# A change to a kernel

A Trainium2 kernel in raw Bass. Each change is traced through the code before it is run; then its result is given, and at the end why.

## The inputs

From the reference program:

~~~python
D_MODEL = 1024
BATCH = 1
SEQ = 128
DEPTH = 2
DEC_BATCH = 1
DEC_SEQ = 512
PAST_LEN = 128
GRID_W = 64
N_SSM_LAYERS = (DEPTH + 1) // 2
N_ATTN_LAYERS = DEPTH // 2
EPS = 1e-6
F_FLOOR = 1e-30
SSD_D_INNER = D_MODEL
SSD_HEAD_DIM = 64
SSD_HEADS = SSD_D_INNER // SSD_HEAD_DIM
SSD_GROUPS = 2
SSD_HPG = SSD_HEADS // SSD_GROUPS
SSD_STATE = 128
SSD_XBC = SSD_D_INNER + 2 * SSD_GROUPS * SSD_STATE
SSD_CONV = 3
SSD_CHUNK = 128
HG_D = D_MODEL
HG_HEAD_DIM = 128
HG_HEADS = HG_D // HG_HEAD_DIM
HG_CHUNK = 32
SSM_IN = SSD_D_INNER + SSD_XBC + 2 * SSD_HEADS + 5 * HG_D
ATTN_HEADS = 16
ATTN_KV_HEADS = 4
ATTN_GROUP = ATTN_HEADS // ATTN_KV_HEADS
ATTN_HEAD_DIM = D_MODEL // ATTN_HEADS
ATTN_IN = (ATTN_HEADS + 2 * ATTN_KV_HEADS) * ATTN_HEAD_DIM
ATTN_BLOCK = 128
ROPE_THETA = 10000.0
FFN_DIM = 2816
FFN_CONV = 3
kernel_name = 'hybrid_ssd_hgrn2_gqa_diffusion_step'
~~~

The reference program's inputs, by name, type and shape:

~~~text
x_prompt: float32 [1, 128, 1024]
x_sample: float32 [1, 512, 1024]
cache_k: float32 [1, 1, 4, 128, 64]
cache_v: float32 [1, 1, 4, 128, 64]
state_ssd: float32 [1, 1, 2, 16, 64, 128]
state_hgrn: float32 [1, 1, 2, 8, 128, 128]
c: float32 [1, 1024]
c_ctx: float32 [1024]
ada_w: float32 [2, 1024, 6144]
ada_b: float32 [2, 6144]
norm_g: float32 [2, 4, 1024]
ssm_w_in: float32 [1, 1024, 7712]
ssd_conv_w: float32 [1, 3, 1536]
ssd_conv_b: float32 [1, 1536]
ssd_dt_bias: float32 [1, 2, 16]
ssd_a_log: float32 [1, 2, 16]
ssd_d: float32 [1, 16]
ssd_norm_g: float32 [1, 1024]
hg_lb_logits: float32 [2, 1, 1024]
hg_norm_g: float32 [1, 1024]
ssm_w_out: float32 [1, 2048, 1024]
attn_w_qkv: float32 [1, 1024, 1536]
attn_q_norm: float32 [1, 64]
attn_k_norm: float32 [1, 64]
attn_w_out: float32 [1, 1024, 1024]
ffn_w_up: float32 [2, 1024, 5632]
ffn_conv_w: float32 [2, 3, 5632]
ffn_conv_b: float32 [2, 5632]
ffn_w_down: float32 [2, 2816, 1024]
~~~

## The kernel

This version passes the check below. Parts that the changes do not touch are left out, as marked.

~~~python
from contextlib import ExitStack
import numpy as np
import concourse.bass as bass
from concourse import mybir
F32 = mybir.dt.float32
F32R = mybir.dt.float32r
U8 = mybir.dt.uint8
ALU = mybir.AluOpType
ACT = mybir.ActivationFunctionType
AX_X = mybir.AxisListType.X
P = 128
D_MODEL = 1024
KT = D_MODEL // P
SAMPLE, PROMPT = 512, 128
NT = SAMPLE + PROMPT
HALF = NT // 2
SEQS = ((0, SAMPLE, 1), (SAMPLE, NT, 0))
# ... lines 18 to 24 left out
LEVELS = 7
# ... lines 26 to 34 left out
ADA_RING = 2
N_ADA = 2 * 6 * KT
ADA_W = 2 * D_MODEL
ADA_ROUNDS = N_ADA * P // ADA_W
ADA_BIG = KT - ADA_RING
CP = NT + 1
UP = NT + 3
_SMALL = [("cond", KT * 2), ("ada_b", N_ADA), ("norm_g", 2 * 4 * KT), ("sconv_w", 3 * 12), ("sconv_b", 12),
          ("fconv_w", 2 * 3 * 44), ("fconv_b", 2 * 44), ("ssd_g", KT), ("hg_g", KT), ("ssd_d", KT),
          ("lb", 2 * KT), ("q_g", 1), ("k_g", 1), ("dt_b", 32), ("a_log", 32)]
SMALL = {}
# ... lines 46 to 51 left out
def plan():
# ... lines 53 to 63 left out
    def ffn(layer):
        done = 0
        for p, ks in enumerate(FFN_PARTS):
            while done < min(ks.stop + 1, FFN_T):
                full("gate", (layer, done))
                full("val", (layer, done))
                done += 1
            part(f"ffn{layer}", p)
# ... lines 72 to 100 left out
TILES, N_SLOTS = plan()
LAST_TILE = {}
for _t, (_k, _i, _kts) in enumerate(TILES):
    for _s, _, _ in _kts:
        LAST_TILE[_s] = _t
MID_SLOTS = [_s for _s in range(N_SLOTS) if TILES[LAST_TILE[_s]][2][-1][0] != _s]
MID_COUNT = {_s: _n + 1 for _n, _s in enumerate(MID_SLOTS)}
FIRST_OF = {}
for _t, (_k, _i, _kts) in enumerate(TILES):
    FIRST_OF.setdefault(_k, _t)
    FIRST_OF.setdefault((_k, _i[0] if isinstance(_i, tuple) else _i), _t)
    FIRST_OF.setdefault((_k, _i), _t)
# ... lines 113 to 118 stand in the diff
    if s < S_LATE:
        return s - W_EARLY if s >= W_EARLY else None
    n = s - S_LATE
    x = W_LATE - W_EARLY
    return None if n < x else S_LATE - 1 if n == x else S_LATE - 2 if n == x + 1 else s - W_LATE
def prep_plan():
    at, now = {}, T_OG + KT - 2
    for s in range(S_LATE, N_SLOTS):
        before = slot_before(s)
# ... lines 128 to 158 left out
N_ADALN0, N_HG, N_SSD, N_QK = 0, 1, 9, 10
# ... lines 160 to 175 left out
def hybrid_step(nc, x, x_tok, cond_small, consts, masks8, rope, s_ssd, s_hg, cache_k, cache_v, wstream, wada,
                y_out, k_out, v_out, ssd_out, hg_out):
    yssd_dram = nc.dram_tensor("yssd_scratch", [P, KT * NT], F32).ap()
    with ExitStack() as ctx:
        def sb(name, shape, dt=F32, stack=ctx):
            return stack.enter_context(nc.sbuf_tensor(name, shape, dt))
        def sem(name):
            return ctx.enter_context(nc.semaphore(name))
# ... lines 184 to 191 left out
        hh = sb("hh", [P, KT, NT], F32R)
        with ExitStack() as ph:
            av = sb("av", [P, TT, KV_HEADS * HD], F32, ph)
        hl = sb("hl", [P, KT, NT], F32R)
        ybuf = sb("ybuf", [P, KT, NT])
        sq = sb("sq", [P, 2, NT + 2])
        rtb = sb("rtb", [P, 2 * NT])
        rt, rb = rtb[:, 0:NT], rtb[:, NT:2 * NT]
        ygs = rtb[:, 0:D_MODEL]
        with ExitStack() as ph:
            _ = sb("wk01", [P, 2, NT + 4], F32, ph)
            hg6 = sb("hg6", [P, 2, NT + 4], F32R, ph)
        wk = sb("wk", [P, 4, NT + 4])
        cm = sb("cm", [P, 8, P])
        m8 = sb("m8", [P, 2 * LEVELS * 64 + P], U8)
        small = sb("small", [P, N_SMALL])
        mod = sb("mod", [P, N_ADA, 2])
        condT = sb("condT", [P, KT, 32])
        scal = sb("scal", [P, 6, KT, 2])
# ... lines 211 to 215 left out
        wkf = flat(wk[:])
        junk = flat(sq[:])[:, 0:D_MODEL]
        gbc = adaring[:].rearrange("p (c n) -> p c n", c=2)
        def par(name, a=None, b=None):
            lo, hi = SMALL[name]
            return small[:, lo:hi] if a is None else small[:, lo + a:lo + (a + 1 if b is None else b)]
# ... lines 222 to 253 left out
        tps = [tp, flat(sq[:])[:, 0:2 * HG_SET * P].rearrange("p (d h t) -> p d h t", d=2, h=HG_SET)]
        qp = wk[:, 0:2, 0:HG_SET * P].rearrange("p d (h t) -> p d h t", h=HG_SET)
        ktok = wk[:, 2:4, 0:HG_SET * P].rearrange("p d (h t) -> p d h t", h=HG_SET)
        mask_in = ybuf[:, 0:2].rearrange("p f t -> p (f t)")[:, 0:2 * LEVELS * 64 + P]
        sfin, xw = sq[:, 0, 0:512], sq[:, 1, 0:512]
        heads4 = lambda a: a.rearrange("p d (h t) -> p d h t", h=4)
        egs = [eg, heads4(wk[:, 2:4, 0:512])]
        ecs = [ec, heads4(sq[:, :, 0:512])]
        xds = [[xd[:, 0], xd[:, 1]], [rt[:, 0:512], rb[:, 0:512]]]
        cbms = [[cbm[:, 0], cbm[:, 1]], [rt[:, 512:NT], rb[:, 512:NT]]]
        xk = sb("xk", [P, TT, D_MODEL])
        xT = flat(xk[:]).rearrange("p (f t) -> p f t", f=KT)
        with ExitStack() as ph:
            adabig = sb("adabig", [P, ADA_BIG, ADA_W], F32, ph)
# ... lines 268 to 279 left out
        def pr(p, par):
            i = 2 * (p % 4) + par
            return wk[:, i, 0:NT] if i < 4 else sq[:, i - 4, 0:NT] if i < 6 else (rt, rb)[i - 6]
# ... lines 283 to 304 left out
            return pg[:, 1, 512:1024] if d else ps[:, 3, :]
        def ada_slot(n):
            if n < ADA_BIG:
                return adabig[:, n]
            return adaring[:] if n % 2 == 0 else ybuf[:, 4:8].rearrange("p f t -> p (f t)")[:, 0:ADA_W]
        def ada_row_of(r):
            return rb[:, 0:512] if r else ybuf[:, 3, 0:512]
# ... lines 312 to 317 stand in the diff
        ada_loaded = [sem(f"ada_loaded{i}") for i in range(ADA_RING)]
        whi_ready = sem("whi_ready")
        wlo_ready = sem("wlo_ready")
        part_used = sem("part_used")
        tile_ready = sem("tile_ready")
        tile_free = [sem(f"tile_free{i}") for i in range(2)]
        cond_ready = sem("cond_ready")
        cond_zero = sem("cond_zero")
# ... lines 326 to 328 left out
        mod_ready = sem("mod_ready")
# ... lines 330 to 334 left out
        adabig_loaded = [sem(f"adabig_loaded{i}") for i in range(ADA_BIG)]
        rt_ready = sem("rt_ready")
        r_ready = sem("r_ready")
        t_ready = sem("t_ready")
        aff_ready = sem("aff_ready")
        h_ready = sem("h_ready")
# ... lines 341 to 434 left out
        def modulated(eng, i):
            eng.wait_ge(mod_ready, -(-i // (2 * KT)))
# ... lines 437 to 453 left out
        def key_swap(r):
            return 2 * (r // 2), slice(r % 2 * HALF, (r % 2 + 1) * HALF)
# ... lines 456 to 471 left out
        def diagonal_bank(d):
            return pg[:, 0, 0:512] if d else ps[:, 0, :]
        def mod_at(layer, part, ft, c):
            i = (layer * 6 + part) * KT + ft
            return mod[:, i, c:c + 1]
        @block.sync
# ... lines 478 to 485 stand in the diff
                    return
                if n >= KT:
                    sp.wait_ge(ada_step_done, n - ADA_RING + 1)
                if n == 2 * KT + 1:
                    sp.wait_ge(yssd_out, 32)
                sp.dma_start(ada_slot(n), wada[n]).then_inc(ada_loaded[n % ADA_RING], 16)
            def load_w(s):
                if s >= RING:
                    sp.wait_ge(wlo_ready, s - RING + 1)
# ... lines 495 to 502 stand in the diff
                load_w(s)
                for n in ada_steps(s - 2):
                    load_ada(n)
            for tt in range(TT):
                sp.wait_ge(x_ready, 3 * TT + tt + 1)
                sp.dma_start(y_out[:, tt], xk[:, tt]).then_inc(y_written, 16)
            sp.wait_ge(y_written, 16 * TT)
        @block.tensor
        def _(pe):
            def ada_step(n):
                r, k = divmod(n, KT)
                w = ada_slot(n)
                if n < ADA_BIG:
                    pe.wait_ge(adabig_loaded[n], 16)
                else:
                    pe.wait_ge(ada_loaded[n % ADA_RING], 16 * ((n - ADA_BIG) // ADA_RING + 1))
                if k == 0 and r:
                    if r == 1:
                        pe.wait_ge(rt_ready, 1)
                    if r >= 3:
                        pe.wait_ge(mod_ready, r - 1)
# ... lines 524 to 537 left out
            def gemm(t, h_base=None, steps=None):
                kind, _, kts = TILES[t]
                out = tile_of(t)
                first, end = steps or (0, len(kts))
                if t >= 2 and first == 0:
                    pe.wait_ge(tile_free[t % 2], t // 2)
                for n, (s, pos, k) in list(enumerate(kts))[first:end]:
                    if n == first:
                        pe.wait_ge(wlo_ready, s + 1)
                    if h_base is not None:
                        pe.wait_ge(h_ready, h_base + k + 1)
                    for m, (a, w) in enumerate(((hh, whi), (hl, whi), (hh, wlo))):
                        for half in range(2):
                            last = nc.tensor.matmul(out[:, half], w[:, s % 2, pos, :],
                                                    a[:, k, half * HALF:(half + 1) * HALF],
                                                    start=n == 0 and m == 0, stop=n == len(kts) - 1 and m == 2)
                if end < len(kts):
                    return
                last.then_inc(tile_ready, 1)
                for n in ada_steps(t):
                    ada_step(n)
                if t in ADA_TURNS:
                    ada_turn(ADA_TURNS[t])
            def norm(n, which=ONES):
# ... lines 562 to 566 left out
                for i in range(count):
                    if n in POOLED:
                        src = rt
                    else:
                        pe.wait_ge(sq_ready, NORM_BASE[n] + i + 1)
                        src = sq[:, (NORM_BASE[n] + i) % 2]
                    for half in range(2):
                        last = nc.tensor.matmul(pn[:, half], cm[:, which, :], src[:, half * HALF:(half + 1) * HALF],
# ... lines 575 to 582 left out
            def turn(n, t, src):
                pe.wait_ge(tile_free[t % 2], t // 2 + 1)
                if n:
                    pe.wait_ge(vt_done, n)
                bank = ps[:, 0:2].rearrange("p a b -> p (a b)")
                for tt in range(TT):
                    last = nc.tensor.transpose(bank[:, tt * P:(tt + 1) * P], src[:, tt * P:(tt + 1) * P],
                                               cm[:, IDENT, :])
                last.then_inc(vt_ready, 1)
            def ssd(g, z1):
# ... lines 593 to 595 left out
                tok = lambda t: slice(t * P, (t + 1) * P)
# ... lines 597 to 607 left out
                pe.wait_ge(mod_ready, 2)
                for n, (d, t) in enumerate(SSD_STATES):
# ... lines 610 to 617 left out
                    while a < b:
                        c = min(b, (a // KT + 1) * KT)
                        gemm(z1 + a // KT, steps=(a % KT, a % KT + c - a))
# ... lines 621 to 642 left out
                for n, (t, q) in enumerate(SSD_UNITS):
# ... lines 644 to 650 left out
                    for h in range(4):
                        o = ps[64 * (h % 2):64 * (h % 2) + 64, 3, (h // 2) * P:(h // 2 + 1) * P]
                        hp = slice((4 * q + h) * SSD_P, (4 * q + h + 1) * SSD_P)
# ... lines 654 to 661 left out
            def hgrn(g):
# ... lines 663 to 677 left out
                for p, pair in enumerate(HG_PAIRS):
                    np_ = g * len(HG_PAIRS) + p
                    tok = [slice(t * P, (t + 1) * P) for t in pair]
# ... lines 681 to 733 left out
            def up(t, a, b, need=0):
# ... lines 735 to 740 left out
                hi, lo = split_pair(s)
                half = a // HALF
                out = tile_of(t)[:, half, a - half * HALF:b - half * HALF]
                for k in range(KT):
                    for m, (h, w) in enumerate(((hh, hi), (hl, hi), (hh, lo))):
# ... lines 746 to 752 left out
            def operands(stage, k):
                if stage == "out":
                    if k < KT:
                        return (*hg_pair(k), hg_ready, k + 1)
                    return hh[:, k - KT], hl[:, k - KT], hs_ready2, k - KT + 1
                if stage == "aout":
                    return hh[:, k], hl[:, k], as_ready, k + 1
                gi = (FFN_T if stage == "ffn1" else 0) + k
                return gh[:, gi % G_RING], gl[:, gi % G_RING], g_ready, gi + 1
            def mat(t):
                _, (stage, p, tt), kts = TILES[t]
# ... lines 764 to 767 left out
                tok = slice(tt * P, (tt + 1) * P)
# ... lines 769 to 771 left out
                for i, ch in order:
                    s, _, k = kts[i]
# ... lines 774 to 777 left out
                    hi, lo = split_pair(s)
                    for m, (a, w) in enumerate(((a_hi, hi), (a_hi, lo), (a_lo, hi))):
# ... lines 780 to 790 left out
            def turned_over(n, tt):
# ... lines 792 to 796 left out
                for ft in range(KT):
                    last = nc.tensor.transpose(ps[:, 2 * (q % 2) + ft // 4, ft % 4 * P:(ft % 4 + 1) * P],
                                               yt[:, tt, ft * P:(ft + 1) * P], cm[:, IDENT, :])
                last.then_inc(tp_ready, 1)
            def gates(n):
# ... lines 802 to 806 left out
                for c in range(2):
                    for ft in range(KT):
                        last = nc.tensor.transpose(ps[:, 2 * c + ft // 4, ft % 4 * P:(ft % 4 + 1) * P],
                                                   scal[:, 1, ft, c:c + 1].broadcast_to([P, P]), cm[:, IDENT, :])
# ... lines 811 to 819 left out
            def stage(name):
                for t in STAGE_TILES[name]:
                    if TILES[t][0] == "mat":
                        mat(t)
                        if name == "out" and t == FIRST_OF["mat"] + TT:
                            norm(N_SSD)
                    elif TILES[t][1][1] == 0:
                        if TILES[t][0] == "gate":
# ... lines 828 to 834 stand in the diff
                ada_step(n)
# ... lines 836 to 845 stand in the diff
            pe.wait_ge(att_zero, 1)
            pe.wait_ge(yu_done, 2 * len(SSD_UNITS))
            for g in range(2):
                for i in range(16):
                    gemm(t)
                    if i == 13 and g:
                        pe.wait_ge(o_done[1], len(HG_PAIRS))
                    if i > 12:
                        turn(4 * g + i - 12, t - 1, wk[:, (i - 13) % 2])
                    t += 1
                turn(4 * g + 4, t - 1, wk[:, 1])
                pe.wait_ge(vt_done, 4 * g + 5)
                pe.wait_ge(mod_ready, 4 + 2 * g)
                hgrn(g)
            for h in range(KT):
                gemm(t)
# ... lines 862 to 896 left out
            for i in range(2):
                turn(9 + i, FIRST_OF["av"] + i, wk[:, 2 + i])
# ... lines 899 to 923 left out
            def att_turn(p, k):
# ... lines 925 to 928 left out
                _, by_act, by_dve = att_count(p, k)
# ... lines 930 to 937 left out
            def att_pv(p, late):
# ... lines 939 to 942 left out
                _, by_act, by_dve = att_count(p + 1)
# ... lines 944 to 975 left out
        def _(act):
            chain = [0]
            prepped = [0]
            def link(ins):
                chain[0] += 1
                ins.then_inc(ach, 1)
                act.wait_ge(ach, chain[0])
            def cast(s):
                act.wait_ge(w_loaded[s % RING], 16 * (s // RING + 1))
                before = slot_before(s)
                if before in MID_COUNT:
                    act.wait_ge(part_used, MID_COUNT[before])
                elif before is not None:
                    act.wait_ge(tile_ready, LAST_TILE[before] + 1)
                nc.scalar.copy(split_pair(s)[0], flat(ring[:, s % RING])).then_inc(whi_ready, 1)
            def prep(t):
                upto = min(TILES[t][2][-1][0] + 2, S_LATE)
                for s in range(prepped[0], upto):
                    cast(s)
                prepped[0] = max(prepped[0], upto)
            def preps(t):
                for s in PREP_AT.get(t, []):
                    cast(s)
            def squares(n, src, waits, width=D_MODEL, tiles=None):
                for i in tiles or range(NORMS[n]):
                    c = NORM_BASE[n] + i
                    waits(i)
                    if c >= 2:
                        m = max(m for m in range(len(NORMS)) if NORM_BASE[m] <= c - 2)
                        if m in POOLED:
                            act.wait_ge(ac_ready, ac_count(c - 1))
                        else:
                            act.wait_ge(nsum_ready, ns_count(m) + c - 1 - NORM_BASE[m])
                    nc.scalar.activation(sq[:, c % 2, 0:NT], src(i), ACT.Square,
                                         scale=float(width) ** -0.5).then_inc(sq_ready, 1)
            def root(n):
                act.wait_ge(nsum_ready, ns_count(n + 1))
# ... lines 1013 to 1030 stand in the diff
                    act.wait_ge(ada_turned, r)
                nc.scalar.copy(ada_row_of(r), ada_bank(r)).then_inc(ada_row, 1)
            def arrived(t):
                if t in ADA_TURNS:
                    ada_copy(ADA_TURNS[t])
                act.wait_ge(tile_ready, t + 1)
            def conv_in(t, n):
# ... lines 1038 to 1041 left out
                nc.scalar.copy(wk[:, n % 2, 1:HALF + 1], a)
                nc.scalar.copy(wk[:, n % 2, HALF + 1:SAMPLE + 1], b[:, 0:SAMPLE - HALF])
                nc.scalar.copy(wk[:, n % 2, SAMPLE + 2:UP - 1], b[:, SAMPLE - HALF:]).then_inc(tile_free[t % 2], 1)
            def evac(t, dst, func=ACT.Copy, scale=1.0):
                arrived(t)
                nc.scalar.activation(two(dst), tile_of(t), func, scale=scale).then_inc(tile_free[t % 2], 1)
# ... lines 1048 to 1054 left out
            def ssd(g, z1):
# ... lines 1056 to 1058 left out
                for i in range(4):
                    if i == 0:
                        act.wait_ge(conv_done, 6 * (g + 1))
                    last = nc.scalar.activation(ybuf[:, 4 * g + i], xsT[:, i], ACT.Copy,
                                                scale=par("ssd_d", 4 * g + i))
# ... lines 1064 to 1071 left out
                for i in range(1, 4):
                    evac(z1 + i - 1, zs[:, i], ACT.Silu)
                    if i < 3:
                        prep(z1 + i)
                def step_sizes(n, d):
# ... lines 1077 to 1079 left out
                    for h in range(4):
                        c = d * 16 + HPG * g + 4 * q + h
                        last = nc.scalar.activation(rah[:, d, h], cm[:, (LE, GE)[d], :], ACT.Copy,
                                                    scale=adth[:, t, c:c + 1].bitcast(F32))
# ... lines 1084 to 1134 left out
            def stats(n, tt):
# ... lines 1136 to 1140 left out
                nc.scalar.activation(ss[:, q, 1:2], ss[:, q, 0:1], ACT.Sqrt, bias=EPS,
                                     scale=1.0 / D_MODEL).then_inc(std_ready, 1)
            def stats_x(n, tt):
# ... lines 1144 to 1147 left out
                nc.scalar.activation(ss[:, q, 3:4], ss[:, q, 2:3], ACT.Sqrt, bias=EPS,
                                     scale=1.0 / D_MODEL).then_inc(std2_ready, 1)
            def modulate(n, tt, b):
                q = n * TT + tt
                layer, which = ((0, 1), (1, 0), (1, 1))[n]
# ... lines 1153 to 1156 left out
                for ft in range(4 * b, 4 * b + 4):
                    o = q % 2 * D_MODEL + ft * P
                    last = nc.scalar.activation(wkf[:, o:o + P],
                                                ps[:, 2 * (q % 2) + ft // 4, ft % 4 * P:(ft % 4 + 1) * P],
                                                ACT.Identity, scale=scal[:, 0, ft, c:c + 1],
                                                bias=mod_at(layer, 3 * which, ft, c))
# ... lines 1163 to 1171 left out
            def up_tile(t):
                kind, (layer, k), _ = TILES[t]
                n = 12 + layer * 2 * FFN_T + 2 * k + (kind == "val")
                conv_in(t, n)
                if kind == "gate":
                    act.wait_ge(conv_ready, n + 1)
                    gi = layer * FFN_T + k
                    if gi:
                        act.wait_ge(g_ready, gi)
                    nc.scalar.activation(sq[:, 0, 0:CP], wk[:, 2 + n % 2, 0:CP], ACT.Silu).then_inc(conv_done, 1)
            def stage(name):
                n = TURN[name]
                for t in STAGE_TILES[name]:
                    kind, i, _ = TILES[t]
# ... lines 1186 to 1189 left out
                    _, p, tt = i
# ... lines 1191 to 1206 left out
                    modulate(n, TT - 1, 0)
            def ssd_norm(i):
                if i < 4:
                    squares(N_SSD, lambda f: xT[:, f], lambda f: act.wait_ge(yssd_in, 16) if f == 0 else None,
                            tiles=[2 * i, 2 * i + 1])
                if i == TT + 1:
                    root(N_SSD)
# ... lines 1214 to 1234 stand in the diff
                    nc.scalar.activation(eal[:], par("a_log"), ACT.Exp)
                    link(nc.scalar.activation(dtw[:, 2], dtw[:, 1], ACT.Exp, scale=-1.0))
                    nc.scalar.activation(dtw[:, 1], dtw[:, 2], ACT.Ln, bias=1.0).then_inc(dt_log, 1)
                    t += 1
                for i in range(6):
                    prep(t)
                    if n == 6:
# ... lines 1242 to 1245 left out
                    a, b = conv_cols(wk[:, 2 + n % 2])
# ... lines 1247 to 1250 left out
                prep(t)
# ... lines 1252 to 1254 left out
                prep(t + 1)
                ssd(g, t + 1)
                t += 4
            for g in range(2):
# ... lines 1259 to 1261 left out
                for i in range(4):
                    prep(t)
# ... lines 1264 to 1267 left out
                for d in range(2):
                    for i in range(4):
                        prep(t)
                        arrived(t)
                        nc.scalar.activation(two(fg[:, d, i]), tile_of(t), ACT.Sigmoid)
                        nc.scalar.activation(two(kg[:, d, i]), tile_of(t), ACT.Sigmoid,
                                             scale=-1.0).then_inc(tile_free[t % 2], 1)
                        t += 1
                for i in range(4):
                    prep(t)
                    if i >= 2:
                        act.wait_ge(vt_ready, 4 * g + i)
                    evac(t, wk[:, i % 2, 0:NT])
# ... lines 1281 to 1288 left out
            for h in range(KT):
                prep(t)
                preps(t)
                squares(N_HG + h, lambda i, h=h: ybuf[:, h], lambda i: None, width=P)
                if h >= 2:
                    act.wait_ge(og_done, h - 1)
                evac(t, wk[:, h % 2, 0:NT], ACT.Silu)
# ... lines 1296 to 1302 left out
            act.wait_ge(mod_ready, ADA_ROUNDS)
# ... lines 1304 to 1306 left out
            for i in range(N_HEAD_TILES + 2):
                t = t0 + i
                preps(t)
                if i < N_HEAD_TILES:
                    dst = head_tile(i)
                    evac(t, dst)
                    squares(N_QK + i, lambda _, dst=dst: dst, lambda _, t=t: act.wait_ge(*nt(t)), width=HD)
                else:
                    evac(t, wk[:, 2 + i - N_HEAD_TILES, 0:NT])
                if 1 <= i <= N_HEAD_TILES:
                    root(N_QK + i - 1)
                if 4 <= i < 4 + 2 * K_TILES:
# ... lines 1319 to 1321 left out
                    link(nc.scalar.copy(ak[HD:P, k + 1, toks], ak[HD:P, k, toks]))
# ... lines 1323 to 1330 left out
            def att_exp(p, par):
# ... lines 1332 to 1336 left out
                nc.scalar.activation(pr(p, par)[:, 0:n], scores(p, par), ACT.Exp, scale=HD ** -0.5,
                                     bias=mxs[:, p % 4, 1, par:par + 1],
# ... lines 1339 to 1356 left out
            for f in range(KT):
                act.wait_ge(ao_done, NPAIR)
                nc.scalar.copy(hh[:, f], ybuf[:, f]).then_inc(asc_ready, 1)
# ... lines 1360 to 1362 left out
        def _(dve):
            chain = [0]
            prepped = [0]
            V = nc.vector
            def link(ins):
                chain[0] += 1
                ins.then_inc(vch, 1)
                dve.wait_ge(vch, chain[0])
            def rest(s):
                dve.wait_ge(whi_ready, s + 1)
                hi, lo = split_pair(s)
                V.tensor_tensor(lo, flat(ring[:, s % RING]), hi.bitcast(F32), ALU.subtract).then_inc(wlo_ready, 1)
            def prep(t):
                upto = min(TILES[t][2][-1][0] + 2, S_LATE)
                for s in range(prepped[0], upto):
                    rest(s)
                prepped[0] = max(prepped[0], upto)
            def preps(t):
                for s in PREP_AT.get(t, []):
                    rest(s)
            def ada_bias(r):
                dve.wait_ge(ada_turned, r + 1)
                lo, hi = 2 * KT * r, 2 * KT * (r + 1)
                b = par("ada_b", lo, hi).rearrange("p (j b) -> p j b", j=4).unsqueeze(3).broadcast_to([P, 4, 4, 2])
                V.tensor_tensor(mod[:, lo:hi].rearrange("p (j b) c -> p j b c", j=4),
                                ada_bank(r).rearrange("p (b j e) -> p j b e", b=4, j=4)[:, :, :, 0:2], b,
                                ALU.add).then_inc(mod_ready, 1)
            def recip(n):
                dve.wait_ge(rt_ready, n + 1)
                V.reciprocal(rb[:], rt[:]).then_inc(r_ready, 1)
                dve.wait_ge(r_ready, n + 1)
# ... lines 1394 to 1417 stand in the diff
                if n:
                    dve.wait_ge(gt_ready, 2 * n)
                i = (layer * 6 + 3 * which + 2) * KT
                gcol = (layer * 4 + 2 * which + 1) * KT
                g = par("norm_g", gcol, gcol + KT).unsqueeze(2).broadcast_to([P, KT, 2])
                V.tensor_tensor(scal[:, 1], mod[:, i:i + KT, :], g, ALU.mult).then_inc(gate_ready, 1)
                if n < 3:
                    layer, which = divmod(n + 1, 2)
                    i = (layer * 6 + 3 * which + 1) * KT
                    gcol = (layer * 4 + 2 * which) * KT
                    g = par("norm_g", gcol, gcol + KT).unsqueeze(2).broadcast_to([P, KT, 2])
                    V.scalar_tensor_tensor(out=scal[:, 0], in0=mod[:, i:i + KT, :], scalar=1.0, in1=g,
                                           op0=ALU.add, op1=ALU.mult)
            def add_half(t, tt, ch, first=False):
                y, out = yt[:, tt, ch * 512:(ch + 1) * 512], pg[:, t % 2, ch * 512:(ch + 1) * 512]
                return V.tensor_tensor(y, y, out, ALU.add)
            def new_x(n, tt):
                q = n * TT + tt
                dve.wait_ge(std_ready, q + 1)
                link(V.reciprocal(ss[:, q, 4:5], ss[:, q, 1:2]))
# ... lines 1438 to 1440 left out
                V.scalar_tensor_tensor(out=xk[:, tt], in0=ygs, scalar=ss[:, q, 4:5], in1=xk[:, tt],
                                       op0=ALU.mult, op1=ALU.add).then_inc(x_ready, 1)
            def normed(n, tt):
                q = n * TT + tt
                dve.wait_ge(std2_ready, q + 1)
                link(V.reciprocal(ss[:, q, 5:6], ss[:, q, 3:4]))
                V.tensor_scalar(yt[:, tt], xk[:, tt], ss[:, q, 5:6], None, ALU.mult).then_inc(xn_ready, 1)
            def affine_tok(n, tt):
                q = n * TT + tt
                layer, which = divmod(n + 1, 2)
                dve.wait_ge(tp_ready, q + 1)
                for ft in range(4, KT):
                    o = q % 2 * D_MODEL + ft * P
                    last = V.tensor_scalar(wkf[:, o:o + P], ps[:, 2 * (q % 2) + 1, (ft - 4) * P:(ft - 3) * P],
                                           scal[:, 0, ft, 0:1], mod_at(layer, 3 * which, ft, 0), ALU.mult, ALU.add)
                link(last)
            def split_tok(n, tt, b):
                q = n * TT + tt
                tok = slice(tt * P, (tt + 1) * P)
# ... lines 1460 to 1463 left out
                link(V.tensor_copy(hh[:, 4 * b:4 * b + 4, tok], tmp))
                V.tensor_tensor(hl[:, 4 * b:4 * b + 4, tok], tmp, hh[:, 4 * b:4 * b + 4, tok].bitcast(F32),
                                ALU.subtract).then_inc(ht_ready, 1)
            def mat_tile(t):
                _, (name, p, tt), _ = TILES[t]
# ... lines 1469 to 1472 left out
                if left:
# ... lines 1474 to 1479 left out
                    else:
                        V.tensor_tensor(yt[:, tt], yt[:, tt], out, ALU.add).then_inc(tile_free[t % 2], 1)
# ... lines 1482 to 1503 left out
                if tt == TT - 1 and soon:
                    rest(soon[0])
                if tt >= 2:
                    split_tok(n, tt - 2, 1)
                if tt == TT - 1:
                    new_x(n, tt)
                    split_tok(n, tt - 1, 0)
                    for s in soon[1:]:
                        rest(s)
# ... lines 1513 to 1517 left out
            def pads():
                for c in (0, SAMPLE + 1, UP - 1):
                    last = V.memset(wk[:, 0:2, c:c + 1], 0.0)
                link(last)
            def conv(t, n, w, b):
                dve.wait_ge(tile_free[t % 2], t // 2 + 1)
                u, c = wk[:, n % 2], wk[:, 2 + n % 2, 0:CP]
                link(V.tensor_scalar(c, u[:, 1:CP + 1], w[1], b, ALU.mult, ALU.add))
                link(V.scalar_tensor_tensor(out=c, in0=u[:, 0:CP], scalar=w[0], in1=c, op0=ALU.mult, op1=ALU.add))
                ins = V.scalar_tensor_tensor(out=c, in0=u[:, 2:CP + 2], scalar=w[2], in1=c, op0=ALU.mult, op1=ALU.add)
                ins.then_inc(conv_ready, 1)
            def per_head(a, n):
                return a.unsqueeze(2).broadcast_to([P, a.shape[1], n])
            def ssd(g, z1):
                ns = len(SSD_STATES)
                hs = lambda d: slice(d * 16 + HPG * g, d * 16 + HPG * (g + 1))
# ... lines 1534 to 1536 left out
                link(last)
                dve.wait_ge(tr_done, 7 * (g + 1))
                dve.wait_ge(s0_in, 16 * 2 * (g + 1))
                for i, (d, t) in enumerate(SSD_STATES):
                    n = g * ns + i
                    if i in (4, 7):
                        prep(z1 + (1 if i == 4 else 2))
# ... lines 1544 to 1556 left out
                    link(V.tensor_tensor(view(st[:, d, nxt]), view(st[:, d, t]),
                                         per_head(dect[:, 2 * d + 1, t], SSD_P), ALU.mult))
                    dve.wait_ge(ls_ready, n + 1)
                    V.tensor_tensor(st[:, d, nxt], st[:, d, nxt], ps[:, 3, :], ALU.add).then_inc(st_ready, 1)
# ... lines 1561 to 1570 left out
                def add_output(n):
# ... lines 1572 to 1574 left out
                    V.tensor_tensor(y, y, ps[:, 3, 0:2 * P].rearrange("p (f t) -> p f t", f=2),
                                    ALU.add).then_inc(yu_done, 1)
# ... lines 1577 to 1579 left out
                for i, (t, q) in enumerate(SSD_UNITS):
# ... lines 1581 to 1593 left out
                    for d in range(2):
                        dve.wait_ge(ex_ready, 2 * u + d + 1)
                        V.tensor_tensor(egs[u % 2][:, d], egs[u % 2][:, d],
                                        cbms[u // 2 % 2][d].unsqueeze(1).broadcast_to([P, 4, P]),
                                        ALU.mult).then_inc(g_done, 1)
                        dve.wait_ge(exc_ready, 2 * u + d + 1)
                        V.tensor_tensor(ecs[u % 2][:, d], ecs[u % 2][:, d],
                                        bcT[:, 1, t * P:(t + 1) * P].unsqueeze(1).broadcast_to([P, 4, P]),
# ... lines 1602 to 1611 left out
            def hgrn(g):
                def decays(p):
                    np_ = g * len(HG_PAIRS) + p
                    for d in range(2):
                        tok = slice(HG_PAIRS[p][d] * P, (HG_PAIRS[p][d] + 1) * P)
                        pairs = fg[:, d, :, tok].rearrange("p h (b t) -> p h b t", t=2)
                        last = V.tensor_tensor(tlevel(np_, d, 1), pairs[:, :, :, 0], pairs[:, :, :, 1], ALU.mult)
                    for i in range(1, LEVELS):
                        link(last)
# ... lines 1621 to 1623 left out
                def start(p):
                    np_ = g * len(HG_PAIRS) + p
                    for d in range(2):
                        tok = slice(HG_PAIRS[p][d] * P, (HG_PAIRS[p][d] + 1) * P)
# ... lines 1628 to 1631 left out
                        V.copy_predicated(att[:, d], m8[:, 2 * LEVELS * 64:].unsqueeze(1).broadcast_to([P, HG_SET, P]),
# ... lines 1633 to 1636 left out
                for p, pair in enumerate(HG_PAIRS):
                    np_ = g * len(HG_PAIRS) + p
                    tok = [slice(t * P, (t + 1) * P) for t in pair]
                    for i in range(LEVELS):
                        w = 1 << i
                        for d in range(2):
# ... lines 1643 to 1645 left out
                            mask = m8[:, mo:mo + 64].rearrange("p (b w) -> p b w", w=w).unsqueeze(1)
# ... lines 1647 to 1653 left out
                            V.tensor_tensor(q, q, decay.unsqueeze(3).broadcast_to([P, HG_SET, 64 // w, w]),
# ... lines 1655 to 1657 left out
                            V.copy_predicated(halves(att[:, d], w, 1 - d), mask.broadcast_to([P, HG_SET, 64 // w, w]),
# ... lines 1659 to 1662 left out
                    for d in range(2):
# ... lines 1664 to 1672 left out
                        V.tensor_tensor(o, o, ps[:, 2 - d, :].rearrange("p (h t) -> p h t", h=HG_SET),
                                        ALU.add).then_inc(o_done[d], 1)
                    if p < len(HG_PAIRS) - 1:
                        for d in range(2):
# ... lines 1677 to 1685 left out
                            for h in range(HG_SET):
                                last = V.scalar_tensor_tensor(out=hst[:, d, h], in0=hst[:, d, h],
                                                              scalar=tlevel(np_, d, LEVELS)[:, h], in1=src[:, h],
                                                              op0=ALU.mult, op1=ALU.add)
                            last.then_inc(hs_done, 1)
            def up_tile(t):
                kind, (layer, k), _ = TILES[t]
                val = kind == "val"
                n = 12 + layer * 2 * FFN_T + 2 * k + val
                feat = k + val * FFN_T
                conv(t, n, [par("fconv_w", (layer * 3 + tap) * 44 + feat) for tap in range(3)],
                     par("fconv_b", layer * 44 + feat))
                if not val:
                    return
                gi = layer * FFN_T + k
# ... lines 1701 to 1704 left out
                for lo, hi, c in SEQS:
                    o = 1 - c
                    last = V.tensor_tensor(sq[:, 1, lo:hi], wk[:, 2 + n % 2, lo + o:hi + o],
                                           sq[:, 0, lo + o:hi + o], ALU.mult)
                link(last)
                link(V.tensor_copy(gh[:, gi % G_RING], sq[:, 1, 0:NT]))
                V.tensor_tensor(gl[:, gi % G_RING], sq[:, 1, 0:NT], gh[:, gi % G_RING].bitcast(F32),
# ... lines 1712 to 1724 left out
            def ssd_norm(i):
                if i == TT + 1:
                    recip(N_SSD)
                    dve.wait_ge(tile_ready, FIRST_OF["mat"])
                for f in {TT + 1: (0, 1, 2), TT + 2: (3, 4, 5), TT + 3: (6, 7)}.get(i, ()):
                    V.scalar_tensor_tensor(out=xT[:, f], in0=xT[:, f], scalar=par("ssd_g", f), in1=rb,
                                           op0=ALU.mult, op1=ALU.mult).then_inc(ssn_ready, 1)
                for f in {TT + 2: (0, 1), TT + 3: (2, 3), TT + 4: (4, 5), TT + 5: (6, 7)}.get(i, ()):
# ... lines 1733 to 1755 stand in the diff
                    V.tensor_tensor(dtw[:, 0], raw[:, :, 0:32], par("dt_b").unsqueeze(1).broadcast_to([P, TT, 32]),
                                    ALU.add).then_inc(vt_done, 1)
                    dve.wait_ge(vt_done, 1)
                    V.scalar_tensor_tensor(out=dtw[:, 1], in0=dtw[:, 0], scalar=-1.0, in1=dtw[:, 0],
                                           op0=ALU.mult, op1=ALU.max).then_inc(dt_abs, 1)
                    dve.wait_ge(dt_log, 1)
                    link(V.scalar_tensor_tensor(out=dtt[:], in0=dtw[:, 0], scalar=0.0, in1=dtw[:, 1],
                                                op0=ALU.max, op1=ALU.add))
                    V.scalar_tensor_tensor(out=adt[:], in0=dtt[:], scalar=-1.0,
                                           in1=eal[:].unsqueeze(1).broadcast_to([P, TT, 32]),
                                           op0=ALU.mult, op1=ALU.mult).then_inc(dt_ready, 1)
                    dve.wait_ge(dt_ready, 1)
                    link(V.tensor_copy(adth[:], adt[:]))
# ... lines 1769 to 1772 left out
                for i in range(6):
                    prep(t)
# ... lines 1775 to 1780 left out
                prep(t)
                prep(t + 1)
                if g == 0:
                    ada_bias(1)
# ... lines 1785 to 1790 left out
            for g in range(2):
                for i in range(4):
                    prep(t)
                    t += 1
                for d in range(2):
                    for i in range(4):
                        prep(t)
                        dve.wait_ge(tile_free[t % 2], t // 2 + 1)
                        c = d * KT + g * HG_SET + i
                        link(V.tensor_scalar(fg[:, d, i], fg[:, d, i], lbt[:, 1, c:c + 1], lbt[:, 0, c:c + 1],
                                             ALU.mult, ALU.add))
# ... lines 1802 to 1804 left out
                        if t in ADA_TURNS:
                            ada_bias(ADA_TURNS[t])
                        t += 1
                for i in range(4):
                    prep(t)
                    t += 1
                dve.wait_ge(fk_ready, 8 * (g + 1))
                ada_bias(3 + 2 * g)
                dve.wait_ge(vt_ready, 4 * g + 5)
                hgrn(g)
            def hg_rest(h):
                dve.wait_ge(hgc_ready, h + 1)
                hi, lo = hg_pair(h)
                V.tensor_tensor(lo, ybuf[:, h], hi.bitcast(F32), ALU.subtract).then_inc(hg_ready, 1)
            mixers_done(dve)
            for h in range(KT):
                prep(t)
                preps(t)
                recip(N_HG + h)
# ... lines 1824 to 1826 left out
                link(V.tensor_tensor(ybuf[:, h], ybuf[:, h], rb, ALU.mult))
                V.scalar_tensor_tensor(out=ybuf[:, h], in0=ybuf[:, h], scalar=par("hg_g", h), in1=wk[:, h % 2, 0:NT],
# ... lines 1829 to 1835 left out
            def qk_finish(j):
# ... lines 1837 to 1839 left out
                recip(N_QK + j)
                V.scalar_tensor_tensor(out=buf, in0=buf, scalar=par("k_g" if j < K_TILES else "q_g"), in1=rb[:],
                                       op0=ALU.mult, op1=ALU.mult).then_inc(qk_norm, 1)
            def rope_apply(j):
# ... lines 1844 to 1847 left out
                V.tensor_tensor(wk[:, 0, 0:SAMPLE], ps[:, 1, :], cs[:, 1], ALU.mult)
                link(V.tensor_tensor(buf, buf, cs[:, 0], ALU.mult))
                V.tensor_tensor(buf, buf, wk[:, 0, 0:SAMPLE], ALU.add).then_inc(rope_done, 1)
# ... lines 1851 to 1857 left out
            def att_max(p):
# ... lines 1859 to 1861 left out
                link(last)
                V.tensor_scalar(mxs[:, p % 4, 1], mxs[:, p % 4, 0], -HD ** -0.5, None, ALU.mult).then_inc(mx_ready, 1)
            def att_prob(p):
                n = P if ATT_PAIRS[p][1] == PROMPT_TT else NT
                dve.wait_ge(pe_exp, 2 * (p + 1))
                link(V.reciprocal(mxs[:, p % 4, 3], mxs[:, p % 4, 2]))
# ... lines 1868 to 1891 left out
            for f in range(KT):
                dve.wait_ge(asc_ready, f + 1)
                V.tensor_tensor(hl[:, f], ybuf[:, f], hh[:, f].bitcast(F32), ALU.subtract).then_inc(as_ready, 1)
# ... lines 1895 to 1898 left out
        def _(pool):
            G = nc.gpsimd
            def add_squares(n):
                if n:
                    pool.wait_ge(r_ready, n)
                for i in range(NORMS[n]):
# ... lines 1905 to 1907 left out
                    if i == 0:
                        G.tensor_copy(rt[:], sq[:, c % 2, 0:NT]).then_inc(ac_ready, 1)
                    else:
                        pool.wait_ge(ac_ready, k)
                        G.tensor_tensor(rt[:], rt[:], sq[:, c % 2, 0:NT], ALU.add).then_inc(ac_ready, 1)
# ... lines 1913 to 1928 left out
            for g in range(SSD_GROUPS):
                if g:
                    pool.wait_ge(yu_done, len(SSD_UNITS))
                else:
                    pool.wait_ge(h_ready, KT)
# ... lines 1934 to 2000 left out
def qp_need(np_, i, d):
    base = np_ * (4 + 2 * LEVELS)
    return base + 4 if i == 0 else base + 4 + 2 * (i - 1) + d + 1
def constant_arrays():
# ... lines 2005 to 2013 left out
    m8 = []
# ... lines 2015 to 2023 left out
    m8 = np.concatenate(m8, axis=1).astype(np.float32)
# ... lines 2025 to 2037 left out
def kernel(**inputs):
# ... lines 2039 to 2041 left out
    cm, m8, rope = constant_arrays()
# ... lines 2043 to 2121 left out
~~~

## The check

Each version is built for the chip and then run in the instruction-level simulator with its race detector on. The run must end, and the outputs must be finite and agree with the reference within bounds. A version can fail by a data race, a semaphore race, a deadlock, NaN or inf, wrong values, a read of memory that it has not written, or a refusal by the build. The simulator fills memory that was never written with NaN and refuses most reads of bytes that still belong to an earlier tile. The race detector takes semaphore waits and drains, with what follows from them, as order. Queue order serves between TensorE's matmuls and transposes, except in the row-tile case below; on another engine it does not order a compute instruction's write after an earlier compute instruction's read, whatever the distance. It also counts as data races, when nothing orders them, two engines on one PSUM bank and 32-partition quadrant, reads included; two matmuls from different row tiles of one tiling mode into one bank and quadrant; and two Pool instructions in which different Q7 cores both read or both write the same 16 partitions, the cores being counted from each operand's start partition. A wait on an engine's compute instruction covers its earlier compute instructions. Most reads of SBUF or PSUM bytes last written under another tensor's name are refused, padding included.

## Change 1, to the kernel above

~~~diff
--- before.py
+++ after.py
@@ -113,6 +113,7 @@
 STAGE_TILES = {_g: [_t for _t, (_k, _i, _) in enumerate(TILES)
                     if (_k == "mat" and _i[0] == _g) or (_k in ("gate", "val") and f"ffn{_i[0]}" == _g)] for _g in PARTS}
 W_EARLY, W_LATE = 2, 5
+FIRST_LEAD = 3
 S_LATE = TILES[FIRST_OF["mat"]][2][0][0]
 T_OG = FIRST_OF["og"]
 def slot_before(s):
@@ -312,6 +313,7 @@
         def ada_bank(r):
             return ps[:, 2 + r % 2, :] if r else pg[:, 1, 512:1024]
         small_in = sem("small_in")
+        masks_in = sem("masks_in")
         x_in = sem("x_in")
         x_again = sem("x_again")
         w_loaded = [sem(f"w_loaded{i}") for i in range(RING)]
@@ -478,8 +480,9 @@
         def _(sp):
             sp.dma_start(small[:], cond_small).then_inc(small_in, 16)
             sp.dma_start(cm[:], consts).then_inc(small_in, 16)
-            sp.dma_start(xT[:], x).then_inc(x_in, 16)
-            sp.dma_start(mask_in, masks8).then_inc(small_in, 16)
+            for half in range(2):
+                ft = slice(half * KT // 2, (half + 1) * KT // 2)
+                sp.dma_start(xT[:, ft], x[:, ft]).then_inc(x_in, 16)
             def load_ada(n):
                 if n < ADA_BIG:
                     sp.dma_start(ada_slot(n), wada[n]).then_inc(adabig_loaded[n], 16)
@@ -495,8 +498,10 @@
                 sp.dma_start(ring[:, s % RING], wstream[s]).then_inc(w_loaded[s % RING], 16)
             for n in range(KT):
                 load_ada(n)
+            sp.wait_ge(adabig_loaded[ADA_BIG - 1], 16)
             for s in range(RING - 1):
                 load_w(s)
+            sp.dma_start(mask_in, masks8).then_inc(masks_in, 16)
             for n in ada_steps(0):
                 load_ada(n)
             for s in range(RING - 1, N_SLOTS):
@@ -828,7 +833,7 @@
                             open_stage(t, TURN[name] - 1)
                     else:
                         both(t)
-            pe.wait_ge(small_in, 48)
+            pe.wait_ge(small_in, 32)
             norm(N_ADALN0)
             pe.wait_ge(cond_ready, 1)
             for n in range(KT):
@@ -836,10 +841,15 @@
             ada_turn(0)
             t = 0
             for g in range(SSD_GROUPS):
-                for _ in range(8 if g == 0 else 7):
-                    gemm(t, h_base=0 if t == 0 else None)
-                    if t == 1:
-                        turn(0, 0, sq[:, 0])
+                if g == 0:
+                    for k in range(KT + FIRST_LEAD):
+                        for t, n in ((0, k), (1, k - FIRST_LEAD)):
+                            if 0 <= n < KT:
+                                gemm(t, h_base=0, steps=(n, n + 1))
+                    turn(0, 0, sq[:, 0])
+                    t = 2
+                for _ in range(6 if g == 0 else 7):
+                    gemm(t)
                     t += 1
                 ssd(g, t)
                 t += 3
@@ -1013,18 +1023,13 @@
                 if n:
                     act.wait_ge(r_ready, n)
                 nc.scalar.activation(two(rt[:]), pn, ACT.Sqrt, bias=EPS).then_inc(rt_ready, 1)
-            def affine(k, layer, which, base):
-                modulated(act, (layer * 6 + 3 * which + 2) * KT)
-                for ft in range(KT):
-                    n = k * KT + ft
-                    act.wait_ge(t_ready, n + 1)
-                    if ft >= 2:
-                        act.wait_ge(h_ready, base + ft - 1)
-                    for lo, hi, c in SEQS:
-                        last = nc.scalar.activation(wk[:, 2 + ft % 2, lo:hi], wk[:, ft % 2, lo:hi], ACT.Identity,
-                                                    scale=scal[:, 0, ft, c:c + 1],
-                                                    bias=mod_at(layer, 3 * which, ft, c))
-                    last.then_inc(aff_ready, 1)
+            def affine(ft):
+                if ft >= 4:
+                    act.wait_ge(h_ready, ft - 3)
+                for lo, hi, c in SEQS:
+                    last = nc.scalar.activation(wk[:, ft % 4, lo:hi], xT[:, ft, lo:hi], ACT.Identity,
+                                                scale=scal[:, 0, ft, c:c + 1], bias=mod_at(0, 0, ft, c))
+                last.then_inc(aff_ready, 1)
             def ada_copy(r):
                 act.wait_ge(ada_step_done, KT * (r + 1))
                 if r:
@@ -1214,21 +1219,26 @@
                 for f in {TT + 1: (0, 1, 2), TT + 2: (3, 4, 5), TT + 3: (6, 7)}.get(i, ()):
                     act.wait_ge(ssn_ready, f + 1)
                     nc.scalar.copy(hh[:, f], xT[:, f]).then_inc(ssc_ready, 1)
-            act.wait_ge(small_in, 48)
+            act.wait_ge(small_in, 32)
             act.wait_ge(cond_zero, 1)
             nc.scalar.activation(condT[:, :, 0:2], par("cond").rearrange("p (k c) -> p k c", c=2),
                                  ACT.Silu).then_inc(cond_ready, 1)
             act.wait_ge(lb_d, 1)
             nc.scalar.activation(lbt[:, 1], lbt[:, 0], ACT.Exp).then_inc(lb_e, 1)
-            squares(N_ADALN0, lambda i: xT[:, i], lambda i: act.wait_ge(x_in, 16) if i == 0 else None)
+            squares(N_ADALN0, lambda i: xT[:, i], lambda i: act.wait_ge(x_in, 32 if i >= KT // 2 else 16))
             root(N_ADALN0)
             ada_copy(0)
-            prep(0)
-            affine(0, 0, 0, 0)
+            act.wait_ge(t_ready, KT + 1)
+            for ft in range(KT):
+                affine(ft)
+                if ft == 0:
+                    cast(0)
+                if ft == 2:
+                    cast(1)
+            prepped[0] = 2
             t = n = 0
             for g in range(SSD_GROUPS):
                 if g == 0:
-                    prep(t)
                     evac(t, sq[:, 0, 0:NT])
                     prep(t + 1)
                     act.wait_ge(dt_abs, 1)
@@ -1394,24 +1404,23 @@
             def split(dst, src, n):
                 link(V.tensor_copy(dst[0], src))
                 V.tensor_tensor(dst[1], src, dst[0].bitcast(F32), ALU.subtract).then_inc(h_ready, 1)
-            def adaln(k, layer, which, base, n):
-                modulated(dve, (layer * 6 + 3 * which + 2) * KT)
-                i = (layer * 6 + 3 * which + 1) * KT
-                gcol = (layer * 4 + 2 * which) * KT
-                g = par("norm_g", gcol, gcol + KT).unsqueeze(2).broadcast_to([P, KT, 2])
-                link(V.scalar_tensor_tensor(out=scal[:, 0], in0=mod[:, i:i + KT, :], scalar=1.0, in1=g,
-                                            op0=ALU.add, op1=ALU.mult))
-                if n != N_ADALN0:
-                    recip(n)
-                for ft in range(KT + 1):
-                    if ft < KT:
-                        if ft >= 2:
-                            dve.wait_ge(aff_ready, k * KT + ft - 1)
-                        V.tensor_tensor(wk[:, ft % 2, 0:NT], xT[:, ft], rb[:], ALU.mult).then_inc(t_ready, 1)
-                    if ft:
-                        f = ft - 1
-                        dve.wait_ge(aff_ready, k * KT + f + 1)
-                        split((hh[:, f], hl[:, f]), wk[:, 2 + f % 2, 0:NT], base + f)
+            def adaln():
+                recip(N_ADALN0)
+                for ft in range(KT):
+                    V.tensor_tensor(xT[:, ft], xT[:, ft], rb[:], ALU.mult).then_inc(t_ready, 1)
+                ada_bias(0)
+                dve.wait_ge(mod_ready, 1)
+                g = par("norm_g", 0, KT).unsqueeze(2).broadcast_to([P, KT, 2])
+                V.scalar_tensor_tensor(out=scal[:, 0], in0=mod[:, KT:2 * KT, :], scalar=1.0, in1=g,
+                                       op0=ALU.add, op1=ALU.mult).then_inc(t_ready, 1)
+                for ft in range(KT):
+                    dve.wait_ge(aff_ready, ft + 1)
+                    split((hh[:, ft], hl[:, ft]), wk[:, ft % 4, 0:NT], ft)
+                    if ft == 0:
+                        rest(0)
+                    if ft == 2:
+                        rest(1)
+                prepped[0] = 2
             def gates(n):
                 layer, which = divmod(n, 2)
                 dve.wait_ge(mod_ready, ADA_ROUNDS)
@@ -1733,23 +1742,21 @@
                     dve.wait_ge(ssc_ready, f + 1)
                     V.tensor_tensor(hl[:, f], xT[:, f], hh[:, f].bitcast(F32), ALU.subtract).then_inc(hs_ready2, 1)
             V.memset(condT[:], 0.0).then_inc(cond_zero, 1)
-            dve.wait_ge(small_in, 48)
-            link(V.tensor_copy(m8[:], mask_in))
+            dve.wait_ge(small_in, 32)
             V.tensor_tensor(lbt[:, 0], par("lb"), par("lb"), ALU.subtract).then_inc(lb_d, 1)
             dve.wait_ge(lb_e, 1)
             link(V.reciprocal(lbt[:, 2], lbt[:, 1]))
             link(V.tensor_tensor(lbt[:, 3], lbt[:, 1], lbt[:, 2], ALU.mult))
             link(V.tensor_tensor(lbt[:, 0], lbt[:, 3], lbt[:, 3], ALU.subtract))
             link(V.tensor_scalar(lbt[:, 1], lbt[:, 0], -1.0, 1.0, ALU.mult, ALU.add))
-            recip(N_ADALN0)
-            ada_bias(0)
-            prep(0)
-            adaln(0, 0, 0, 0, N_ADALN0)
+            adaln()
+            dve.wait_ge(h_ready, KT)
             pads()
+            dve.wait_ge(masks_in, 16)
+            link(V.tensor_copy(m8[:], mask_in))
             t = n = 0
             for g in range(SSD_GROUPS):
                 if g == 0:
-                    prep(t)
                     prep(t + 1)
                     dve.wait_ge(vt_ready, 1)
                     raw = ps[:, 0:2].rearrange("p a b -> p (a b)")[:, 0:NT].rearrange("p (t n) -> p t n", t=TT)
~~~

### Trace

1. Hunks in order.
 - `FIRST_LEAD = 3` is a new constant.
 - `masks_in` is a new semaphore.
 - SP: the load of `xT` becomes two DMAs, each +16 on `x_in`. The mask load moves behind the `load_w` prologue and increments `masks_in`. SP also waits on `adabig_loaded[ADA_BIG - 1]`.
 - PE: `small_in` 48 becomes 32. Tiles 0 and 1 are interleaved by k, and `turn(0, ...)` follows both.
 - ACT: `affine(ft)` reads `xT` and writes `wk[:, ft % 4]`; the waits on `x_in` are 16 then 32; casts 0 and 1 move in between.
 - DVE: `adaln()` multiplies `xT` in place, then does `ada_bias(0)`, `scal`, the splits and rests 0 and 1. The copy of `m8` moves after `pads()`.

2. PE counts. With KT = 8 and a lead of 3, k runs 0..10. Trips 0, 1, 2 run only tile 0 with n = k. Trip 3 runs (0,3) and (1,0). Trip 7 runs (0,7) and (1,4). Trips 8..10 run (1,5), (1,6), (1,7). `gemm` with `steps=(7, 8)` gives end 8 = len(kts) if a tile has 8 k-steps, so `tile_ready` rises once per tile, 0 before 1. `start` is at n == 0 only. Then `t = 2`, six gemms end at t = 8, as eight did before. Counts agree.

3. Can the open accumulation of tile 1 lose its bits while tile 0 closes at trip 7? `ada_steps(0)` run there, while tile 1 has received n = 0..3. Round 1 goes to `ada_bank(1)` = `ps[:, 3, :]`. Round 0's bank is `pg[:, 1, 512:1024]`, which looks like part of an odd tile, but `ada_turn(0)` precedes the loop. ACT and DVE read that bank before `mod_ready`, and tile 1's first matmul waits for `h_ready`, raised after `dve.wait_ge(mod_ready, 1)`. The definition of `tile_of` is left out; `add_half` uses `pg[:, t % 2]`, and round 1 in `ps` is separate from that. Closed on the printed lines.

4. Weights. `wlo_ready` s + 1 is required on every single-step call. ACT does `cast(0)` after affine 0 and `cast(1)` after affine 2; DVE does `rest(0)` after split 0 and `rest(1)` after split 2. Each DVE wait on `whi_ready` follows an ACT cast that does not depend on that rest. ACT reaches affine 4 needing `h_ready` 1, raised by split 0. No cycle. SP's new wait on the ada load needs only that DMA, and the first `RING - 1` weight loads have no wait.

5. `wk` rotation. `affine(4)` rewrites `wk[:, 0]`, last read by split 0, and waits for `h_ready` ft - 3 = 1. `affine(7)` waits 4, raised by split 3. `split` reads `wk` after `aff_ready` ft + 1. `pads()` writes `wk[:, 0:2]` after `dve.wait_ge(h_ready, KT)`, so the engine's own earlier reads are ordered. Later ACT writes of `wk` by `conv_in` follow `tile_ready`, hence all eight `h_ready`.

6. In-place `xT`. DVE's multiply overwrites what ACT's squares read. `recip` waits `rt_ready` 1 from `root`, which stands after the squares on ACT, and a wait covers earlier instructions. ACT's affine waits `t_ready` KT + 1 = 9: eight multiplies and the `scal` write. `mod` is covered too, because DVE waited `mod_ready` 1 before that ninth increment. Every byte is written before it is read.

7. Masks. `mask_in` is 2·7·64 + 128 = 1024 columns of `ybuf[:, 0:2]`. `ada_row_of(0)` uses `ybuf[:, 3]`, and the odd ada slot uses `ybuf[:, 4:8]`: disjoint. DVE waits `masks_in` 16, a semaphore of one DMA. ACT's `ybuf` writes in `ssd` wait for `conv_done` 6, with six convs that stand after the `m8` copy on DVE. Pool starts at `h_ready` KT, now earlier than the `m8` copy; its following lines are left out, so nothing is concluded there.

8. `small_in` at 32: exactly two DMAs, `small` and `cm`, increment it now, so 32 is the full total. That wait is sound.

9. `x_in`: the two halves are issued back to back:
 `sp.dma_start(xT[:, ft], x[:, ft]).then_inc(x_in, 16)` for half 0 and half 1, with no wait between. The total is 32. ACT's squares use `act.wait_ge(x_in, 32 if i >= KT // 2 else 16)`. For i = 0..3 the threshold is 16; for i = 4..7 it is 32. Can 16 be reached without half 0 having landed? The Trainium skill's DMA page states that a DMA's 16 comes as +1 from each engine, that engines finish independently, and that two DMAs in flight sharing one semaphore let a wait for the first's 16 pass on the second's early completions; it asks for one semaphore per in-flight transfer. For example, 12 from half 0 and 4 from half 1 make 16 while four engines of half 0 are outstanding.

10. Does another line order the halves? SP issues both on one queue, but the same page says completion is not FIFO per issuing engine. ACT's earlier waits are `small_in` 32, `cond_zero` and `lb_d`, none of which concerns `x`. So at i = 0 the wait of 16 can be met by either DMA's increments. The ring loads keep separate semaphores (`ada_loaded[n % ADA_RING]`, `w_loaded[s % RING]`), and this wait has no such separation. The wait for 32 at i = 4 is sound, but comes after four squares have read `xT[:, 0..3]`.

11. Turn and evacuation. ACT's `evac(0, sq[:, 0])` waits `tile_ready` 1, frees tile 0, and PE's `turn(0, ...)` waits `tile_free[0]` 1. If `prep(1)` casts slot 2, that waits on a tile's `tile_ready`, which PE raises before the turn. No hang.

12. Weighing. The counts, rotation, in-place update and masks hold on the printed lines. The one fault is the partial wait on `x_in`, present on every schedule as a threshold that two unordered DMAs can meet. It stands at the very start of ACT's work. The unordered read of `xT[:, 0..3]` follows from it, so a data-race report is the alternative label. The forecast is a semaphore race on `x_in`.

Verdict before the run: it fails with a semaphore race (chance of passing: 14 in 100).

### Result

The version failed with a semaphore race.

~~~text
SemaphoreRace: Activation (I-15586) waits for semaphore $102 x_in >= 16, which can be met by SP (I-54) (incremented it to 16) and also by SP (I-55) (incremented it to 32): on hardware the wait may pass after either.
~~~

## Trying a fix

Step 9 found it: I-54 and I-55 are the two `xT` half loads, raising `x_in` to 16 and 32 in the message, and I-15586 is the 16-wait in `squares`. Each half needs its own count; `small_in` at 32 is already a full total.

~~~diff
--- before.py
+++ after.py
@@ -316,4 +316,5 @@
         masks_in = sem("masks_in")
         x_in = sem("x_in")
+        x_in_late = sem("x_in_late")
         x_again = sem("x_again")
         w_loaded = [sem(f"w_loaded{i}") for i in range(RING)]
@@ -483,5 +484,5 @@
             for half in range(2):
                 ft = slice(half * KT // 2, (half + 1) * KT // 2)
-                sp.dma_start(xT[:, ft], x[:, ft]).then_inc(x_in, 16)
+                sp.dma_start(xT[:, ft], x[:, ft]).then_inc((x_in, x_in_late)[half], 16)
             def load_ada(n):
                 if n < ADA_BIG:
@@ -1226,5 +1227,5 @@
             act.wait_ge(lb_d, 1)
             nc.scalar.activation(lbt[:, 1], lbt[:, 0], ACT.Exp).then_inc(lb_e, 1)
-            squares(N_ADALN0, lambda i: xT[:, i], lambda i: act.wait_ge(x_in, 32 if i >= KT // 2 else 16))
+            squares(N_ADALN0, lambda i: xT[:, i], lambda i: act.wait_ge(x_in_late if i >= KT // 2 else x_in, 16))
             root(N_ADALN0)
             ada_copy(0)
~~~

Each wait for 16 now counts one DMA alone, so neither half can satisfy the other's threshold, and the split load stays. One more semaphore is taken; a left-out wait on `x_in` for 32 would hang, but none is likely. A second fault may stand behind the first, above all in Pool's left-out lines beside the later `m8` copy. The printed counts and orders agree, so a pass is the likelier end. Chance of passing: 85 in 100.

The patched version passed the check.

The run confirms the cure: each 16 is now the full total of one DMA, so the race is gone in the simulator, though the patched version was not run on a chip. No order beyond the change's own is added, and the split load stays at the price of one more semaphore. The forecast guessed that no left-out line waits for 32 on `x_in`; the run ended without a hang.

## Why change 1 failed

When several DMAs raise one semaphore, an increment that a wait does not count is safe only when it is ordered after that wait or after the increments that the wait does count. The second half's increments were ordered after neither. The Trainium skill's DMA page gives the hardware side: early completions of a later DMA can fill the count of an earlier one.

Before the change one DMA filled `xT`, so 16 was the full count. A chip would be exposed too: that page reports stale partitions on trn2 from this pattern. This kernel was not run there.

The trace in hindsight. Steps 9 and 10 decided it, and the run bore them out. The last sentence of step 6, that every byte is written before it is read, was false for this version: under the partial wait the squares could read `xT[:, 0..3]` before the first half had landed.

Step 3 called itself closed on the printed lines, although it rested on the unprinted `tile_of`. Step 7 left Pool's unprinted lines open, so step 12 went too far in saying that the masks hold on the printed lines. The patched version keeps the tile interleaving, the `wk` rotation, the in-place update of `xT` and the late mask load, and it passes. That settles those doubts for the simulator only. The data race on `xT[:, 0..3]`, given in step 12 as an alternative label, was not what the message reported.

To carry over. When several DMAs raise one semaphore and a consumer waits for a part of their total, check that every increment the wait does not count is ordered after that wait or after the increments it does count; otherwise give each DMA its own semaphore or wait for the full total. Issue order on SP's queue does not make a partial count belong to the first piece.
